# A change to a kernel

A Trainium2 kernel in Tile. Each change is traced through the code before it is run; then its result is given, and at the end why.

## The inputs

From the reference program:

~~~python
D_MODEL = 1024
BATCH = 1
SEQ = 256
DEPTH = 1
GRID_W = 64
CTX_LEN = 256
HEAD_DIM = 64
EPS = 1e-6
ATTN_HEADS = 8
ATTN_KV_HEADS = 2
ATTN_GROUP = ATTN_HEADS // ATTN_KV_HEADS
ATTN_WIDTH = ATTN_HEADS * HEAD_DIM
ATTN_KV_WIDTH = ATTN_KV_HEADS * HEAD_DIM
Q_BLOCK = 128
ROPE_THETA = 10000.0
HYENA_WIDTH = 256
HYENA_ORDER = 2
HYENA_SHORT = 3
HYENA_BANDS = 16
HYENA_POS_DIM = 1 + 2 * HYENA_BANDS
HYENA_FILTER_HIDDEN = 64
HYENA_DECAY_TARGET = 1e-2
HYENA_FAST_DECAY = 0.3
HYENA_SLOW_DECAY = 1.5
RWKV_HEADS = 4
RWKV_WIDTH = RWKV_HEADS * HEAD_DIM
RWKV_DECAY_RANK = 64
RWKV_ICLR_RANK = 64
RWKV_GATE_RANK = 128
RWKV_GN_EPS = 64e-5
RWKV_SPLITS = (RWKV_WIDTH, RWKV_WIDTH, RWKV_WIDTH, 2 * RWKV_DECAY_RANK, 2 * RWKV_ICLR_RANK, RWKV_GATE_RANK)
RWKV_PROJ = 3 * RWKV_WIDTH + 2 * RWKV_DECAY_RANK + 2 * RWKV_ICLR_RANK + RWKV_GATE_RANK
LRU_WIDTH = 256
LRU_BLOCKS = 4
LRU_BLOCK = LRU_WIDTH // LRU_BLOCKS
LRU_CONV = 4
LRU_C = 8.0
N_BRANCH = 4
N_GROUPS = 4
~~~

## The kernel

This version passes the check below. Parts that the changes do not touch are left out, as marked.

~~~python
import math
from contextlib import ExitStack
import numpy as np
import concourse.bass as bass
import concourse.tile as tile
from concourse import mybir
from concourse._compat import with_exitstack
F32 = mybir.dt.float32
F32R = mybir.dt.float32r
I32 = mybir.dt.int32
AF = mybir.ActivationFunctionType
ALU = mybir.AluOpType
AX = mybir.AxisListType
PSUM = bass.MemoryType.PSUM
D = 1024
S = 256
EPS = 1e-6
NE = 16
NSTAT = 2
RANK = [(0, 0, 128), (1, 0, 128), (2, 0, 96), (3, 0, 64), (3, 64, 64), (4, 0, 64), (4, 64, 64), (5, 0, 64),
        (2, 96, 32), (5, 64, 32), (5, 96, 32), (6, 0, 32), (6, 32, 32), (6, 64, 32)]
NGRP = NSTAT + 1 + max(g for g, _, _ in RANK)
assert len(RANK) == NE - NSTAT
NGRP += NGRP % 2
_PV = {}
def _pv_layout():
    off = 0
    for name, n in (
        ("c", 8), ("cc", 8), ("ada_b", 48), ("q_norm", 1), ("k_norm", 1),
        ("hcw", 18), ("hcb", 6), ("fb1", 1), ("fb2", 1), ("skip", 4),
        ("mu", 18), ("w0", 4), ("a0", 4), ("k_k", 2), ("k_a", 2), ("r_k", 2),
        ("ln_w", 2), ("ln_b", 2), ("lcw", 8), ("lcb", 2), ("lba", 4), ("lbx", 4), ("lam", 4),
    ):
        _PV[name] = (off, n)
        off += n
    return off
_NPV = _pv_layout()
def _cols(v):
    return np.ascontiguousarray(v.reshape(-1, 128).T)
def _pack_params(i):
    z = np.zeros(64, np.float32)
    parts = [
        _cols(i["c"]), _cols(i["c_ctx"]), _cols(i["ada_b"]),
        _cols(np.concatenate([i["q_norm"].ravel()] * 2)), _cols(np.concatenate([i["k_norm"].ravel()] * 2)),
        _cols(i["hy_conv_w"]), _cols(i["hy_conv_b"]),
        _cols(np.concatenate([z, i["hy_fb1"].ravel()])), _cols(np.concatenate([i["hy_fb2"].ravel(), z])),
        _cols(i["hy_skip"]), _cols(i["rw_mu"]), _cols(i["rw_w0"]), _cols(i["rw_a0"]),
        _cols(i["rw_k_k"]), _cols(i["rw_k_a"]), _cols(i["rw_r_k"]), _cols(i["rw_ln_w"]), _cols(i["rw_ln_b"]),
        _cols(i["lru_conv_w"]), _cols(i["lru_conv_b"]), _cols(i["lru_ba"]), _cols(i["lru_bx"]), _cols(i["lru_lambda"]),
    ]
    return np.ascontiguousarray(np.concatenate(parts, axis=1), dtype=np.float32)
_CN = {}
_CN_OFF = [0]
def _consts():
    outs = ([], [], [])
    def add(name, a, g=0):
        a = np.asarray(a, np.float32)
        if a.shape[0] < 128:
            a = np.concatenate([a, np.zeros((128 - a.shape[0],) + a.shape[1:], np.float32)])
        a = a.reshape(128, -1)
        _CN[name] = (sum(b.shape[1] for b in outs[g]), a.shape[1])
        outs[g].append(a)
    def add2(name, a):
        add(name, a, 1)
    def add3(name, a):
        add(name, a, 2)
# ... lines 67 to 75 left out
    _FEAT = np.ascontiguousarray(feat.T, dtype=np.float32)
# ... lines 77 to 82 left out
    sT = np.zeros((64, 256))
# ... lines 84 to 87 left out
        sT[d] = -sn[:, a, f] if h == 0 else sn[:, a, f]
# ... lines 89 to 114 left out
    tt = np.arange(64)
# ... lines 116 to 126 left out
    row = lambda v: np.broadcast_to(np.asarray(v, np.float32), (128, len(v)))
# ... lines 128 to 133 left out
    rb, rc = np.zeros(NE), np.zeros(NE)
    for r, (g, o, n) in enumerate(RANK):
        rb[r], rc[r] = 128 * (NSTAT + g) + o, n
# ... lines 137 to 139 left out
_CONST, _CONSTH, _CONSTL = _consts()
T_Q, T_K, T_V, T_HY, T_R, T_RK, T_RV, T_W1, T_A1, T_G1, T_LG, T_LX, T_GT = (
    0, 4, 5, 6, 12, 14, 16, 18, 19, 20, 21, 23, 25)
def _tile_w_in(w):
    w = w.reshape(D, 7296)
    q = w[:, :512].reshape(D, 2, 4, 64).transpose(0, 2, 1, 3).reshape(D, 512)
    w = np.concatenate([q, w[:, 512:]], 1)
    return np.ascontiguousarray(w.reshape(8, 128, 57, 128).transpose(2, 1, 0, 3).reshape(57, 128, 1024))
def _tile_ada(w):
    return np.ascontiguousarray(w.reshape(8, 128, 12, 512).transpose(2, 1, 0, 3).reshape(12, 128, 4096))
def _blockdiag(i):
    out = np.zeros((128, 2, 2, 2, 128), np.float32)
    for a, name in enumerate(("lru_wa", "lru_wx")):
        w = i[name].reshape(2, 4, 64, 64)
        for d in range(2):
            for n in range(4):
                h = n % 2
                out[h * 64:h * 64 + 64, a, d, n // 2, h * 64:h * 64 + 64] = w[d, n]
    return out.reshape(128, 1024)
def _attn_rows(w):
    return np.ascontiguousarray(w.reshape(2, 4, 64, D).transpose(1, 0, 2, 3).reshape(512, D))
def _filter_pack(i):
    out = np.zeros((128, 1024), np.float32)
    out[:64] = i["hy_f3"].reshape(64, 1024)
    out[64:97, :256] = _FEAT
    out[64:97, 256:320] = i["hy_f1"].reshape(33, 64)
    out[64:128, 320:384] = i["hy_f2"].reshape(64, 64)
    return out
# ... lines 168 to 171 left out
        "ada": _tile_ada(i["ada_w"]), "w_in": _tile_w_in(i["w_in"]),
# ... lines 173 to 185 left out
class _Slots:
    def __init__(self, tc):
        self.tc = tc
        self.tag_of = {}
        self.last = {}
    def tile(self, pool, shape, dt, name, tag=None, bufs=1):
        tag = tag or name
        t = pool.tile(shape, dt, name=name, tag=tag, bufs=bufs)
        self.tag_of[t.tensor.name] = (pool.name, tag)
        return t
    def note(self, o, ins):
        n = getattr(getattr(o, "tensor", None), "name", None)
        key = self.tag_of.pop(n, None)
        if key is None:
            return
        if key in self.last:
            self.tc.add_manual_dep(ins.ins, self.last[key].ins.name, mybir.DependencyInfo(
                mybir.DependencyClass.NoSync, mybir.DependencyReason.SCHED_ONLY), reason="slots in order")
        self.last[key] = ins
class _Eng:
    def __init__(self, eng, slots):
        self._e, self._s = eng, slots
    def __getattr__(self, n):
        f = getattr(self._e, n)
        def g(*a, **k):
            r = f(*a, **k)
            self._s.note(k["out"] if "out" in k else a[0], r)
            if k.get("accum_out") is not None:
                self._s.note(k["accum_out"], r)
            return r
        return g
def body(ctx, tc, I, out, dbg=None, upto=None):
    nc = tc.nc
    P = 128
    dbg = dbg or {}
    slots = _Slots(tc)
    V, A, G, T, SP = (_Eng(e, slots) for e in (nc.vector, nc.scalar, nc.gpsimd, nc.tensor, nc.sync))
    mul, add, sub = ALU.mult, ALU.add, ALU.subtract
    def tap(name, ap):
        if name in dbg:
            nc.sync.dma_start(dbg[name], ap)
    def pool(name, stack, side="left", space=None):
        k = {"space": space} if space else {"side": side}
        return stack.enter_context(tc.tile_pool(name=name, bufs=1, **k))
    cp = pool("const", ctx)
    sy, sw, smix, sps = (ctx.enter_context(ExitStack()) for _ in range(4))
    yp = pool("branches", sy)
    wp = pool("wstream", sw)
    mp = pool("mix", smix, side="right")
    ps = pool("psum", sps, space=PSUM)
    RAW, HI = 2, 3
    B2, B4, O2, O4 = 19, 3, 6, 2
    def alloc(pool_, shape, tag, bufs, dt=F32):
        def f(name, dt=dt):
            return slots.tile(pool_, [P] + shape, dt, name, tag, bufs)
        return f
    b2, b4, b8 = alloc(mp, [512], "b2", B2), alloc(mp, [32, 32], "b4", B4), alloc(mp, [32, 64], "b8", 2)
    o2, o4 = alloc(mp, [512], "o2", O2), alloc(mp, [1024], "o4", O4)
    pj_, mm_, mo_ = alloc(ps, [512], "pj", 2), alloc(ps, [512], "mm", 4), alloc(ps, [512], "mo", 2)
    def pj():
        return pj_("pj")
    def mm():
        return mm_("mm")
    def mo():
        return mo_("mo")
    def act(o, i, f=AF.Copy, **k):
        A.activation(out=o, in_=i, func=f, **k)
    def stt(o, a, s, b, op0=mul, op1=add, eng=V):
        eng.scalar_tensor_tensor(out=o, in0=a, scalar=s, in1=b, op0=op0, op1=op1)
    def ts(o, a, s1, s2=None, op0=mul, op1=add, eng=V):
        if s2 is None:
            eng.tensor_scalar(out=o, in0=a, scalar1=s1, scalar2=None, op0=op0)
        else:
            eng.tensor_scalar(out=o, in0=a, scalar1=s1, scalar2=s2, op0=op0, op1=op1)
    def tt(o, a, b, op=mul, eng=V):
        eng.tensor_tensor(out=o, in0=a, in1=b, op=op)
    def cpy(o, i):
        V.tensor_copy(out=o, in_=i)
    def red(o, i, op=add):
        V.tensor_reduce(out=o, in_=i, axis=AX.X, op=op)
    def mmul(o, l, r, start=True, stop=True, shared=False):
        T.matmul(out=o, lhsT=l, rhs=r, start=start, stop=stop, skip_group_check=shared)
    def small(name, shape, bufs=1, p_=cp, dt=F32):
        return slots.tile(p_, [P] + shape, dt, name, name, bufs)
    NCA = 258
# ... lines 271 to 274 left out
    xin = slots.tile(mp, [P, 4, D], F32, "xin", "b16", 1)
    A.dma_start(xin[:, 0:2], I["ctx"].rearrange("(a p) d -> p a d", p=P))
    A.dma_start(xin[:, 2:4], I["x"].rearrange("(a p) d -> p a d", p=P))
    hfp, hydx, dft = b4("hfp"), b4("hydx"), b4("dft")
    hfp, hydx, dft = (q.rearrange("p a b -> p (a b)") for q in (hfp, hydx, dft))
# ... lines 280 to 282 left out
    A.dma_start(cst[:, NCA:], I["cst"][:, NCA:])
    def pc(name):
        o, n = _PV[name]
        return pv[:, o:o + n]
    def cn(name):
        o, n = _CN[name]
        return cst[:, o:o + n]
    ident = cn("ident")
    def tr(o, i):
        T.transpose(out=o, in_=i, identity=ident[:i.shape[0], :i.shape[0]])
    def rsqrt(y, x, tag=""):
        act(y, x, AF.Sqrt)
        V.reciprocal(out=y, in_=y)
        t = small("rsq" + tag, [16], 1)[:, :x.free_size()]
        tt(t, y, y)
        tt(t, t, x)
        ts(t, t, -0.5, 1.5)
        tt(y, y, t)
    def head_rsqrt(sqs, scale, eps, n, psa, big, tag):
        na = n // 128
        nt = len(sqs)
        pn = psa()
        for i, sq in enumerate(sqs):
            for a in range(na):
                c = (i * na + a) * 2
                mmul(pn[:, c:c + 2], sq[:, a * 128:(a + 1) * 128], cn("blk2"))
        k = 2 * nt * na
        x, y = small("hrx" + tag, [16])[:, :k], small("hry" + tag, [16])[:, :k]
        ts(x, pn[:, :k], scale, eps)
        rsqrt(y, x, tag)
        yb = big("hrb")
        if len(yb.shape) == 3:
            yb = yb.rearrange("p a b -> p (a b)")
        yb = yb.rearrange("p (k h d) -> p k h d", h=2, d=64)[:, :k // 2]
        cpy(yb, y.rearrange("p (a h) -> p a h", h=2).unsqueeze(3).to_broadcast([P, k // 2, 2, 64]))
        r = []
        for i in range(nt):
            pb = psa()
            for a in range(na):
                mmul(pb[:, a * 128:(a + 1) * 128], yb[:, i * na + a].rearrange("p h d -> p (h d)"), ident)
            r.append(pb[:, :n])
        return r
    sT = small("sT", [8, 32])
    V.memset(sT, 0.0)
    th = small("th", [16])
    act(th, pv[:, 0:16], AF.Tanh, scale=0.5)
    ts(th, th, 0.5, 0.5)
    tt(sT[:, :, 0:2], pv[:, 0:16].rearrange("p (v j) -> p j v", v=2), th.rearrange("p (v j) -> p j v", v=2))
    adaT = small("adaT", [48, 2])
    def rawt():
        return slots.tile(wp, [P, 1024], F32, "raw", "raw", RAW)
    def ada_block(b, psa):
        pa = psa()
        for q in range(4):
            w = rawt()
            SP.dma_start(w, I["ada"][b, :, q * 1024:(q + 1) * 1024])
            for jj in range(2):
                j = 2 * q + jj
                for g in range(4):
                    mmul(pa[32 * g:32 * g + 32, :128], sT[:, j, :],
                         w[:, jj * 512 + g * 128:jj * 512 + g * 128 + 128], j == 0, j == 7)
        row = small("arow", [128])
        act(row, pa[:, :128])
        pt = psa()
        tr(pt[:, :128], row)
        tt(adaT[:, 4 * b:4 * b + 4, :], pt[:, :128].rearrange("p (g r) -> p g r", r=32)[:, :, 0:2],
           pc("ada_b")[:, 4 * b:4 * b + 4].unsqueeze(2).to_broadcast([P, 4, 2]), add)
    ss, rs = small("ss", [4]), small("rs", [4])
    for a in range(4):
        junk = b8("junk").rearrange("p a b -> p (a b)")[:, :D]
        act(junk, xin[:, a], AF.Square, accum_out=ss[:, a:a + 1])
    ts(ss, ss, 1.0 / D, EPS)
# ... lines 355 to 357 left out
    for b in range(4):
        ada_block(b, mm)
    sc1 = small("sc1", [8, 2])
    ts(sc1, adaT[:, 8:16, :], 1.0, None, add)
    hcx = [[slots.tile(wp, [P, 8, 256], F32R, f"h{s_}{q}", f"h{s_}{q}", 1) for q in range(2)] for s_ in range(2)]
    for j in range(8):
        pt = mm()
        for a in range(4):
            tr(pt[:, a * 128:(a + 1) * 128], xin[:, a, j * 128:(j + 1) * 128])
        h = b2("hf").rearrange("p (a b) -> p a b", a=2)
        for s_ in range(2):
            v = 1 - s_
            act(h[:, s_], pt[:, s_ * 256:(s_ + 1) * 256], AF.Identity, scale=sc1[:, j, v:v + 1], bias=adaT[:, j, v:v + 1])
            cpy(hcx[s_][0][:, j], h[:, s_])
            tt(hcx[s_][1][:, j], h[:, s_], hcx[s_][0][:, j].bitcast(F32), sub, eng=G if s_ == 0 else V)
    ones = small("ones", [128])
    V.memset(ones, 1.0)
    MAGIC = 12582912.0
    def sine(o, p, b, rows):
        a_ = b2("sin")[rows]
        a, k = a_[:, :256], a_[:, 256:]
        ts(a, p, b, None, add)
        ts(k, a, 1.0 / (2 * math.pi), MAGIC)
        ts(k, k, MAGIC, None, sub)
        stt(a, k, -6.28125, a)
        stt(a, k, -(2 * math.pi - 6.28125), a)
        ts(a, a, 3.1415925, -3.1415925, ALU.min, ALU.max)
        act(o, a, AF.Sin)
    lo_, hi_ = slice(0, 64), slice(64, 128)
    hh = b2("hh")
    pf = mm()
    mmul(pf[hi_, :256], hfp[64:97, 256:320], hfp[64:97, 0:256])
    sine(hh[hi_, :256], pf[hi_, :256], pc("fb1")[hi_], hi_)
    pf = mm()
    mmul(pf[lo_, :256], hfp[hi_, 320:384], hh[hi_, :256])
    sine(hh[lo_, :256], pf[lo_, :256], pc("fb2")[lo_], lo_)
    hdec = hydx[:, 0:512].rearrange("p (a c) -> p a c", a=2)
    dft3 = dft.rearrange("p (a f) -> p a f", a=2)
    dfx = hydx[:, 512:1024].rearrange("p (a f) -> p a f", a=2)
    spec = slots.tile(yp, [P, 2, 5, 256], F32, "spec", "spec", 1)
    for o in range(2):
        hsd = b8("hsd").rearrange("p (q a d) t -> p q a (d t)", q=2, a=2).rearrange("p q a (d c) -> p q a d c", d=2)
        hn, sd = hsd[:, 0], hsd[:, 1]
        pt = mm()
        for a in range(2):
            pf = mm()
            mmul(pf, hh[lo_, a * 128:a * 128 + 128], hfp[lo_, o * 512:(o + 1) * 512])
            tt(hn[:, a], pf.rearrange("p (d c) -> p d c", d=2), hdec[:, a:a + 1].to_broadcast([P, 2, 256]))
            ab = b2("hab")
            act(ab, hn[:, a].rearrange("p d c -> p (d c)"), AF.Abs)
            mmul(pt, ones, ab, a == 0, a == 1)
        V.memset(hn[0:1, 0, 1], 0.0)
        rc = b2("hrc")
        act(rc[:, 256:], pt[:, :256])
        tt(rc[:, 256:], pt[:, 256:], rc[:, 256:], add)
        V.reciprocal(out=rc[:, :256], in_=rc[:, 256:])
        rb = rc[:, :256].unsqueeze(1).to_broadcast([P, 2, 256])
        tt(sd[:, 0], hn[:, :, 0], hn[:, :, 1], add, eng=G)
        tt(sd[:, 1], hn[:, :, 0], hn[:, :, 1], sub, eng=G)
        pA, pC, pD = mm(), mm(), mm()
        for f in range(2):
            for a in range(2):
                mmul(pA[:, f * 256:f * 256 + 256], dft3[:, a, f * 128:f * 128 + 128], sd[:, 0, a], a == 0, a == 1)
            for a in range(2):
                mmul(pC[:, f * 256:f * 256 + 256], dfx[:, a, 0:128] if f == 0 else dft3[:, a, 384:512], sd[:, 1, a], a == 0, a == 1)
        for a in range(2):
            mmul(pD[:, :256], dfx[:, a, 128:256], sd[:, 0, a], a == 0, a == 1)
        tt(spec[:, o, 0:2], pA.rearrange("p (f c) -> p f c", f=2), rb)
        tt(spec[:, o, 2:4], pC.rearrange("p (f c) -> p f c", f=2), rb)
        tt(spec[:, o, 4], pD[:, :256], rc[:, :256])
    cnt = [0]
    def split(w, hf):
        hi = slots.tile(wp, [P, 512], F32R, "whi", "whi", HI)
        lo = slots.tile(wp, [P, 512], F32R, "wlo", "wlo", HI)
        w = w[:, hf * 512:hf * 512 + 512]
        act(hi, w)
        cnt[0] += 1
        tt(lo, w, hi.bitcast(F32), sub, eng=G if cnt[0] % 3 else V)
        return hi, lo
    def proj(tile_i, both):
        w = rawt()
        SP.dma_start(w, I["w_in"][tile_i])
        p = pj()
        for hf in range(2):
            hi, lo = split(w, hf)
            for s_ in ((0, 1) if both else (1,)):
                o = p[:, s_ * 256:(s_ + 1) * 256] if both else p[:, 0:256]
                for jj in range(4):
                    j = 4 * hf + jj
                    ws = slice(jj * 128, (jj + 1) * 128)
                    mmul(o, hi[:, ws], hcx[s_][0][:, j], j == 0 and s_ == (0 if both else 1), False, both)
                    mmul(o, hi[:, ws], hcx[s_][1][:, j], False, False, both)
                    mmul(o, lo[:, ws], hcx[s_][0][:, j], False, j == 7, both)
        return p if both else p[:, 0:256]
# ... lines 452 to 455 left out
    def shift_mix(o, p, m, n):
        o3 = o.rearrange("p (n t) -> p n t", n=n)
        p3 = p.rearrange("p (n t) -> p n t", n=n)
        act(o, p, AF.Copy, scale=muc[:, m:m + 1])
        stt(o3[:, :, 1:], p3[:, :, :-1], mu[:, m:m + 1], o3[:, :, 1:])
        stt(o3[:, :, :-1], p3[:, :, 1:], mu[:, 9 + m:10 + m], o3[:, :, :-1])
    rwa = b2("rwa")
    rw2, ra2 = rwa[:, :256], rwa[:, 256:]
    rg2 = slots.tile(mp, [P, 256], F32, "rg2", "rg2", 1)
# ... lines 465 to 482 left out
    for i in range(2):
        shift_mix(vT[i], proj(T_RV + i, True), 4 + i, 2)
    sqs = []
    for i in range(2):
        act(kk[i], kT[i], AF.Copy, scale=pc("k_k")[:, i:i + 1])
        sq = b2("sq")
        act(sq, kk[i], AF.Square)
        sqs.append(sq)
    for i, pb in enumerate(head_rsqrt(sqs, 1.0, 1e-12, 512, mm, b4, "r")):
        tt(kk[i], pb, kk[i])
    rT = [slots.tile(mp, [P, 256], F32, f"rT{i}", f"rT{i}", 1) for i in range(2)]
    for i in range(2):
        shift_mix(rT[i], proj(T_R + i, False), i, 1)
    gs = slots.tile(mp, [P, 256], F32, "gs", "gs", 1)
# ... lines 497 to 499 left out
    RtT = [[slots.tile(mp, [P, 256], F32, f"rt{d}{i}", f"rt{d}{i}", 1) for i in range(2)] for d in range(2)]
    fch = [slots.tile(mp, [P, 2, 8], F32, f"f{d}", f"f{d}", 1) for d in range(2)]
    kds = [slots.tile(mp, [P, 256], F32, f"kds{i}", f"kds{i}", 1) for i in range(2)]
    Xs = slots.tile(mp, [P, 32, 2, 64], F32, "Xs", "b16", 1)
    QX = b8("QX").rearrange("p (d h i t q) s -> p d h i t q s", d=2, i=2, h=2, t=2)
    AT1 = slots.tile(mp, [P, 16, 32], F32, "AT1", "at1", 1)
# ... lines 506 to 508 left out
    def natural(src, name, big, psa, n=4):
        o = big(name).rearrange("p (a c) -> p a c", a=4)
        pb = psa()
        for a in range(n):
            tr(pb[:, a * 128:(a + 1) * 128], src[:, a * 128:(a + 1) * 128])
        act(o.rearrange("p a c -> p (a c)"), pb)
        return o
    Vn = [natural(vT[i], f"Vn{i}", b2, mm) for i in range(2)]
    vX = [slots.tile(mp, [P, 256], F32, f"vX{i}", f"vX{i}", 1) for i in range(2)]
# ... lines 518 to 520 left out
    for i in range(2):
        for d in range(2):
# ... lines 523 to 528 left out
            L = b2("L")
# ... lines 530 to 604 left out
        rows = slice(32 * q, 32 * q + 32)
        V.transpose(out=Lq[rows], in_=Xs[rows, :, 0, 32 * (q % 2):32 * (q % 2) + 32].rearrange("p m t -> p t m"))
# ... lines 607 to 612 left out
    VA, VB = b4("VA"), b4("VB")
    V.transpose(out=VA.rearrange("p m i -> p i m"), in_=Xq)
    V.transpose(out=VB.rearrange("p m c -> p c m"), in_=Xq.rearrange("p i c -> p c i"))
    TT = b8("TT")
# ... lines 617 to 646 left out
    py = [mm()[:, :256].rearrange("p (i t s) -> p i t s", i=2, t=2) for c in range(2)]
    ydone = [0, 0]
    for step in range(8):
        st = []
        for d in range(2):
# ... lines 652 to 663 left out
            zs = slots.tile(mp, [P, 2, 128], F32, "zs", "zs", 2)
# ... lines 665 to 667 left out
        for d, c8, t_, c, cs_, m0, zs in st:
# ... lines 669 to 673 left out
            Us = slots.tile(mp, [P, 2, 128], F32, "Us", "Us", 2)
            act(Us[cs_].rearrange("p i v -> p (i v)"), pu[cs_, :256])
            us.append(Us)
        for (d, c8, t_, c, cs_, m0, zs), Us in zip(st, us):
            old = St[d]
            if step < 7:
# ... lines 680 to 688 left out
                s1 = slots.tile(mp, [P, 2, 128], F32, f"St{d}", f"St{d}", 2)
# ... lines 690 to 724 left out
    yrw = slots.tile(yp, [P, 2, 256], F32, "yrw", "yrw", 1)
# ... lines 726 to 742 left out
    V.reciprocal(out=l2, in_=l2)
# ... lines 744 to 757 left out
    ylr = slots.tile(yp, [P, 2, 256], F32, "ylr", "ylr", 1)
# ... lines 759 to 762 left out
        act(xc, p, AF.Identity, scale=lcw[:, 2 + i:3 + i], bias=pc("lcb")[:, i:i + 1])
# ... lines 764 to 810 left out
    def rope(x):
        pr = mo()[:, :256]
        mmul(pr, rot, x)
        t = o2("rop")[:, :256]
        tt(t, pr, rps)
        tt(x, x, rpc, eng=G)
        tt(x, x, t, add, eng=G)
    rope(kf[:, 256:])
    vs = o2("vs")
    act(vs, proj(T_V, True))
    vn = natural(vs, "vn", o2, mo)
    yat = slots.tile(yp, [P, 4, 256], F32, "yat", "yat", 1)
    for i in range(4):
        p = proj(T_Q + i, False)
        qs = o2("qf")
        q_, sq = qs[:, :256], qs[:, 256:]
        act(sq, p, AF.Square)
        act(q_, p, AF.Copy, scale=pc("q_norm"))
        pq = mo()
        for a in range(2):
            mmul(pq[:, a * 2:a * 2 + 2], sq[:, a * 128:a * 128 + 128], cn("blk2"))
# ... lines 832 to 859 left out
        po = mo()
# ... lines 861 to 866 left out
    dft3 = o4("dft").rearrange("p (a f) -> p a f", a=2)
    idf = o4("idft").rearrange("p (f t) -> p f t", f=4)
    A.dma_start(dft3.rearrange("p a f -> p (a f)"), I["csth"][:, 0:1024])
    A.dma_start(idf.rearrange("p f t -> p (f t)"), I["csth"][:, 2048:3072])
    z6 = [o2(f"z{q}").rearrange("p (i t) -> p i t", i=2) for q in range(3)]
    hcw = pc("hcw")
    for c in range(6):
        p = proj(T_HY + c, False)
        z = z6[c // 2][:, c % 2]
        act(z, p, AF.Identity, scale=hcw[:, 6 + c:7 + c], bias=pc("hcb")[:, c:c + 1])
        stt(z[:, 1:], p[:, :-1], hcw[:, c:c + 1], z[:, 1:])
        stt(z[:, :-1], p[:, 1:], hcw[:, 12 + c:13 + c], z[:, :-1])
    yhy = slots.tile(yp, [P, 2, 256], F32, "yhy", "yhy", 1)
    y = z6[0]
    for o in range(2):
        pt = mo()
# ... lines 883 to 892 left out
        R_, I_ = (q.rearrange("p (f c) -> p f c", f=2) for q in (pR, pI))
        s0, t0 = o2("s0").rearrange("p (f c) -> p f c", f=2), o2("t0").rearrange("p (f c) -> p f c", f=2)
        tt(s0, R_, spec[:, o, 0:2])
        tt(t0, I_, spec[:, o, 2:4])
        tt(s0, s0, t0, sub, eng=G)
# ... lines 898 to 901 left out
        tt(s1, s1, t1, add, eng=G)
        sp = (s0, s1)
        pO = mo()
        for i in range(2):
            for f in range(4):
                mmul(pO[:, i * 256:i * 256 + 256], sp[f // 2][:, f % 2, i * 128:i * 128 + 128], idf[:, f], f == 0, f == 3)
        yo = yhy if o else o2("hy1").rearrange("p (i t) -> p i t", i=2)
        for i in range(2):
            stt(yo[:, i], y[:, i], pc("skip")[:, 2 * o + i:2 * o + i + 1], pO[:, i * 256:i * 256 + 256])
        tt(yo, yo, z6[1 + o], eng=G)
        y = yo
    tap("hy", yhy)
    for b in range(4, 12):
        ada_block(b, mo)
    smix.close()
    MA = 5
    post = pool("post", ctx, side="right")
    moeA = pool("moeA", ctx, side="right")
    smg = ctx.enter_context(ExitStack())
    mg = pool("merge", smg, side="right")
    m8 = alloc(mg, [2048], "m8", 4, F32R)
    rowB = slots.tile(post, [P, 4, D], F32, "rowB", "rowB", 1)
    for v in range(4):
        for hf in range(2):
            vb = slots.tile(mg, [P, 4, 128], F32, "vb", "vb", 2)
            t0 = 16 + v * 8 + hf * 4
            cpy(vb, adaT[:, t0:t0 + 4, 0:1].to_broadcast([P, 4, 128]))
            pb = mo()
            for a in range(4):
                mmul(pb[:, a * 128:a * 128 + 128], vb[:, a], ident)
            act(rowB[:, v, hf * 512:hf * 512 + 512], pb, AF.Identity, bias=1.0 if v == 2 else 0.0)
    x2 = slots.tile(post, [P, 2, D], F32, "x2", "x2", 1)
    A.dma_start(x2, I["x"].rearrange("(a p) d -> p a d", p=P))
    late = slots.tile(post, [P, _CONSTL.shape[1]], F32, "cstl", "cstl", 1)
    A.dma_start(late, I["cstl"])
    def cl(name):
        o, n = _CN[name]
        return late[:, o:o + n]
    mT = slots.tile(mg, [P, 8, 256], F32, "mT", "mT", 1)
    k0 = {0: 0, 1: 4, 2: 6, 3: 8}
    for n_, (br, yb, nk) in enumerate(((3, ylr, 2), (1, yhy, 2), (0, yat, 4), (2, yrw, 2))):
        yh, yl, wh, wl = [], [], [], []
        for k2 in range(nk // 2):
            a = slots.tile(mg, [P, 512], F32R, "yh", "yh", 2)
            b = slots.tile(mg, [P, 512], F32R, "yl", "yl", 2)
            src = yb[:, 2 * k2:2 * k2 + 2].rearrange("p k t -> p (k t)")
            cpy(a, src)
            tt(b, src, a.bitcast(F32), sub)
            u, v = (m8(n).rearrange("p (k c) -> p k c", k=2) for n in ("wbh", "wbl"))
# ... lines 951 to 960 left out
        for m in range(8):
            pg = proj(T_GT + 8 * br + m, False)
            tg = slots.tile(mg, [P, 256], F32, "tg", "tg", 2)
            act(tg, pg, AF.Tanh, scale=0.5)
            pb = mo()[:, :256]
            ms = slice(m * 128, m * 128 + 128)
            for k in range(nk):
                mmul(pb, wh[k][:, ms], yh[k], k == 0, False)
                mmul(pb, wh[k][:, ms], yl[k], False, False)
                mmul(pb, wl[k][:, ms], yh[k], False, k == nk - 1)
            if n_ == 0:
                stt(mT[:, m], tg, 1.0, pb, add, mul)
            else:
                stt(tg, tg, 1.0, pb, add, mul)
                tt(mT[:, m], mT[:, m], tg, add, eng=G)
    tap("mT", mT)
    mh, ml = (m8(n).rearrange("p (k c) -> p k c", k=8) for n in ("mh", "ml"))
    pw = [mm() for _ in range(4)]
    for j in range(8):
        cpy(mh[:, j], mT[:, j])
        tt(ml[:, j], mT[:, j], mh[:, j].bitcast(F32), sub)
        w = rawt()
        SP.dma_start(w, I["w_out"][j * 128:(j + 1) * 128, :])
        for hf in range(2):
            hi, lo = split(w, hf)
            for a in range(2):
                as_ = slice(a * 128, a * 128 + 128)
                o = pw[2 * a + hf]
                mmul(o, mh[:, j, as_], hi, j == 0, False)
                mmul(o, ml[:, j, as_], hi, False, False)
                mmul(o, mh[:, j, as_], lo, False, j == 7)
    for a in range(2):
        for hf in range(2):
            hs = slice(hf * 512, hf * 512 + 512)
            t = slots.tile(mg, [P, 512], F32, "xo", "xo", 2)
            stt(t, pw[2 * a + hf], 0.5, rowB[:, 0, hs], mul, mul)
            tt(x2[:, a, hs], x2[:, a, hs], t, add)
    tap("x2", x2)
    smg.close()
    sw.close()
# ... lines 1001 to 1005 left out
    def hb():
        return hb_("hb")
    def mb():
        return mb_("mb")
    g8 = alloc(p2, [2048], "g8", 2)
    h2 = g8("h2").rearrange("p (a d) -> p a d", a=2)
    sx, rx = small("sx", [2]), small("rx", [2])
    h2h, h2l = (slots.tile(p2, [P, 2, 8, 128], F32R, n, n, 1) for n in ("h2h", "h2l"))
    for a in range(2):
        act(h2[:, a], x2[:, a], AF.Square, accum_out=sx[:, a:a + 1])
    ts(sx, sx, 1.0 / D, EPS)
    rsqrt(rx, sx)
    for a in range(2):
        for hf in range(2):
            hs = slice(hf * 512, hf * 512 + 512)
            stt(h2[:, a, hs], x2[:, a, hs], rx[:, a:a + 1], rowB[:, 2, hs], mul, mul)
            tt(h2[:, a, hs], h2[:, a, hs], rowB[:, 1, hs], add, eng=G)
    h2T = g8("h2T").rearrange("p (j t) -> p j t", j=8)
    for j2 in range(4):
        pt = mb()
        for jj in range(2):
            for a in range(2):
                tr(pt[:, jj * 256 + a * 128:jj * 256 + a * 128 + 128], h2[:, a, 2 * j2 + jj::8])
# ... lines 1029 to 1047 left out
    def first_max(x, name):
        mx, e, oh = small(name + "m", [2, 1], 1, p2), small(name + "e", [2, 4], 1, p2), small(name + "o", [2, 4], 1, p2)
        red(mx, x, ALU.max)
        tt(e, x, mx.to_broadcast([P, 2, 4]), ALU.is_equal)
        stt(e, e, -16.0, io4, mul, add)
        ix = small(name + "i", [2, 1], 1, p2)
        red(ix, e, ALU.min)
        tt(oh, e, ix.to_broadcast([P, 2, 4]), ALU.is_equal)
        return mx, oh
# ... lines 1057 to 1062 left out
    V.reciprocal(out=gv, in_=gv)
# ... lines 1064 to 1075 left out
    V.reciprocal(out=m1, in_=m1)
# ... lines 1077 to 1115 left out
    lt_, slot = small("late", [2, 16], 1, p2), small("slot", [2, 16], 1, p2)
# ... lines 1117 to 1123 left out
    NP = NGRP // 2
# ... lines 1125 to 1129 left out
    red(ovm, ovf, ALU.max)
    ts(ovm, ovm, 0.0, None, ALU.max)
    cpy(ovi[:, 0:1], ovm)
    tap("s12", s12)
    tap("eid", eidf)
    moeB = pool("moeB", ctx)
    MB = 6
    wn = [0]
    def wtile():
        wn[0] += 1
        if wn[0] <= NSTAT * 6 and wn[0] > MA or (wn[0] > NSTAT * 6 and wn[0] % (MA + MB) >= MA):
            return slots.tile(moeB, [P, 2048], F32, "wB", "wB", MB)
        return slots.tile(moeA, [P, 2048], F32, "wA", "wA", MA)
    def wload(name, e, half):
        w = wtile()
        src = I[name]
        src = src[e] if isinstance(e, int) else src[bass.ds(e, 1)].rearrange("a d n -> (a d) n")
        j = src.shape[0] // 128
        src = src.rearrange("(p j) n -> p j n", j=j)
        jj = j // 2
        SP.dma_start(w.rearrange("p (j n) -> p j n", j=jj), src[:, half * jj:(half + 1) * jj])
        return w
# ... lines 1152 to 1156 left out
    def eid(e):
        if isinstance(e, int):
            return e
        if e not in regs:
            r = e[1]
            regs[e] = nc.values_load(eidi[0:1, r:r + 1], engines=[mybir.EngineType.SP], min_val=0, max_val=NE - 1,
                                     skip_runtime_bounds_check_because="sum over a one-hot of 16 experts")
        return regs[e]
    def subs(o, n):
        if n == 96:
            return [(o, 64), (o + 64, 32)]
        return [(o, n)]
    def gather(gp):
        Dh = slots.tile(p2, [P, 2, 256], F32R, "Dh", "Dh", 2)
        Dw = slots.tile(p2, [P, 2, 256], F32, "Dw", "Dw", 2)
        t = slots.tile(p2, [P, 2, 256], F32, "Dt", "Dt", 1)
        for a in range(2):
            ts(t[:, a], cl("iota"), sg[:, a, 0, gp:gp + 1], None, ALU.is_equal)
            stt(Dh[:, a], cl("iota"), sg[:, a, 1, gp:gp + 1], t[:, a], ALU.is_equal, add)
        for a in range(2):
            ts(t[:, a], t[:, a], w12[:, a, 0:1])
            ts(Dw[:, a], cl("iota"), sg[:, a, 1, gp:gp + 1], w12[:, a, 1:2], ALU.is_equal, mul)
            tt(Dw[:, a], Dw[:, a], t[:, a], add, eng=G)
        gT = g8("gT").rearrange("p (j s) -> p j s", j=8)
        for j2 in range(4):
            pg = mb()
            for jj in range(2):
                o = pg[:, jj * 256:jj * 256 + 256]
                j = 2 * j2 + jj
                for a in range(2):
                    mmul(o, h2h[:, a, j], Dh[:, a], a == 0, False)
                    mmul(o, h2l[:, a, j], Dh[:, a], False, a == 1)
            (act if j2 % 2 else cpy)(gT[:, 2 * j2:2 * j2 + 2].rearrange("p j s -> p (j s)"), pg)
        return gT, Dw
    def expert_group(g, gT, Dw):
# ... lines 1192 to 1205 left out
        rows = slice(0, used)
        a_ = slots.tile(p2, [P, 512], F32, "act", "act", 2)
        act(a_[rows], ph[0][rows], AF.Silu)
        tt(a_[rows], a_[rows], ph[1][rows])
        pt = mb()
        for j in range(4):
            tr(pt[:, j * 128:j * 128 + used], a_[rows, j::4])
        aT = slots.tile(p2, [P, 4, 128], F32, "aT", "aT", 2)
# ... lines 1214 to 1219 left out
        DT = slots.tile(p2, [P, 256], F32R, "DT", "DT", 2)
# ... lines 1221 to 1231 left out
        yh, yl = (slots.tile(p2, [P, 1024], F32R, n, n, 2) for n in ("yeh", "yel"))
        for hf in range(2):
            hs = slice(hf * 512, hf * 512 + 512)
            yw = slots.tile(p2, [P, 512], F32, "yw", "yw", 2)
# ... lines 1236 to 1239 left out
    def scatter(ys_):
        for a in range(2):
            as_ = slice(a * 128, a * 128 + 128)
            for hf in range(2):
                hs = slice(hf * 512, hf * 512 + 512)
                po = mb()
                n = len(ys_)
                for q, (yh, yl, DT, rows) in enumerate(ys_):
                    mmul(po, DT[rows, as_], yh[rows, hs], q == 0, False)
                    mmul(po, DT[rows, as_], yl[rows, hs], False, q == n - 1)
                t = slots.tile(p2, [P, 512], F32, "sct", "sct", 2)
                tt(t, po, rowB[:, 3, hs])
                tt(x2[:, a, hs], x2[:, a, hs], t, add, eng=G)
    for gp in range(NP):
        gT, Dw = gather(gp)
# ... lines 1255 to 1261 left out
    with tc.If(over > 0):
        slots.last.clear()
        cwl, ct = small("cwl", [2, 16], 1, p2), small("cwt", [2, 16], 1, p2)
# ... lines 1265 to 1269 left out
        for a in range(2):
            hs_ = slots.tile(p2, [P, 8, 128], F32, "yeh", "yeh", 2)
# ... lines 1272 to 1277 left out
        for e in range(NE):
            w13 = [[wload(name, e, half) for half in range(2)] for name in ("w1", "w3")]
            w2_ = [wload("w2", e, half) for half in range(2)]
            for a in range(2):
# ... lines 1282 to 1288 left out
                a_ = slots.tile(p2, [P, 512], F32, "act", "act", 2)
# ... lines 1290 to 1294 left out
                aT = slots.tile(p2, [P, 4, 128], F32, "aT", "aT", 2)
                act(aT.rearrange("p j s -> p (j s)"), pt)
                for hf in range(2):
                    hs = slice(hf * 512, hf * 512 + 512)
                    po = mb()
                    for j in range(4):
                        o = (j % 2) * 1024 + hf * 512
                        mmul(po, aT[:, j], w2_[j // 2][:, o:o + 512], j == 0, j == 3)
                    t = slots.tile(p2, [P, 512], F32, "sct", "sct", 2)
                    stt(t, po, cwl[:, a, e:e + 1], rowB[:, 3, hs], mul, mul)
                    tt(x2[:, a, hs], x2[:, a, hs], t, add)
        for a in range(2):
            SP.dma_start(ov[:, a], x2[:, a])
@with_exitstack
def tile_hybrid_mixers_moe(ctx: ExitStack, tc: tile.TileContext, inputs, out):
    body(ctx, tc, inputs, out)
def kernel(**inputs):
# ... lines 1312 to 1316 left out
    for name, a in prepare(inputs).items():
        a = np.ascontiguousarray(a)
        arrays[f"in_{name}_dram"] = a
        aps[name] = nc.dram_tensor(f"in_{name}_dram", a.shape, mybir.dt.from_np(a.dtype), kind="ExternalInput").ap()
    out = nc.dram_tensor("out_0_dram", (S, D), F32, kind="ExternalOutput").ap()
# ... lines 1322 to 1326 left out
~~~

## The check

Each version is built for the chip and then run in the instruction-level simulator with its race detector on. The run must end, and the outputs must be finite and agree with the reference within bounds. A version can fail by a data race, a semaphore race, a deadlock, NaN or inf, wrong values, a read of memory that it has not written, or a refusal by the build. The simulator fills memory that was never written with NaN and refuses most reads of bytes that still belong to an earlier tile. Tile gives a tile its slot at its first write; tiles of one tag take their slots in the order in which the code first writes them, while other ready work may be reordered; a deadlock over slots is found when the kernel is built.

## Change 1, to the kernel above

~~~diff
--- before.py
+++ after.py
@@ -17,8 +17,8 @@
 EPS = 1e-6
 NE = 16
 NSTAT = 2
-RANK = [(0, 0, 128), (1, 0, 128), (2, 0, 96), (3, 0, 64), (3, 64, 64), (4, 0, 64), (4, 64, 64), (5, 0, 64),
-        (2, 96, 32), (5, 64, 32), (5, 96, 32), (6, 0, 32), (6, 32, 32), (6, 64, 32)]
+RANK = [(1, 0, 128), (3, 0, 128), (5, 0, 96), (0, 0, 64), (0, 64, 64), (4, 0, 64), (4, 64, 64), (6, 0, 64),
+        (6, 64, 64), (5, 96, 32), (2, 0, 32), (2, 32, 32), (2, 64, 32), (2, 96, 32)]
 NGRP = NSTAT + 1 + max(g for g, _, _ in RANK)
 assert len(RANK) == NE - NSTAT
 NGRP += NGRP % 2
@@ -229,11 +229,13 @@
         return stack.enter_context(tc.tile_pool(name=name, bufs=1, **k))
     cp = pool("const", ctx)
     sy, sw, smix, sps = (ctx.enter_context(ExitStack()) for _ in range(4))
+    keep = pool("keep", ctx)
     yp = pool("branches", sy)
     wp = pool("wstream", sw)
     mp = pool("mix", smix, side="right")
     ps = pool("psum", sps, space=PSUM)
     RAW, HI = 2, 3
+    MA, MB = 7, 4
     B2, B4, O2, O4 = 19, 3, 6, 2
     def alloc(pool_, shape, tag, bufs, dt=F32):
         def f(name, dt=dt):
@@ -322,6 +324,8 @@
                 mmul(pb[:, a * 128:(a + 1) * 128], yb[:, i * na + a].rearrange("p h d -> p (h d)"), ident)
             r.append(pb[:, :n])
         return r
+    ones = small("ones", [128])
+    V.memset(ones, 1.0)
     sT = small("sT", [8, 32])
     V.memset(sT, 0.0)
     th = small("th", [16])
@@ -347,6 +351,31 @@
         tr(pt[:, :128], row)
         tt(adaT[:, 4 * b:4 * b + 4, :], pt[:, :128].rearrange("p (g r) -> p g r", r=32)[:, :, 0:2],
            pc("ada_b")[:, 4 * b:4 * b + 4].unsqueeze(2).to_broadcast([P, 4, 2]), add)
+    rowB = [None, None]
+    def row(v):
+        return rowB[v // 2][:, v % 2]
+    def ada_rows():
+        for q in range(2):
+            rowB[q] = slots.tile(keep, [P, 2, D], F32, f"rowB{q}", f"h0{q}", 1)
+        for b in range(4, 12):
+            v = (b - 4) // 2
+            acc = row(v)[:, (b % 2) * 512:(b % 2) * 512 + 512]
+            for g in range(4):
+                ts(acc[:, g * 128:g * 128 + 128], ident, pc("ada_b")[:, 4 * b + g:4 * b + g + 1], eng=G)
+            for q in range(4):
+                w = rawt()
+                SP.dma_start(w, I["ada"][b, :, q * 1024:(q + 1) * 1024])
+                for jj in range(2):
+                    stt(acc, w[:, jj * 512:jj * 512 + 512], sT[:, 2 * q + jj, 0:1], acc)
+                if q == 3:
+                    pa = mo()
+                    mmul(pa, ones, acc)
+                    act(acc, pa, AF.Identity, bias=1.0 if v == 2 else 0.0)
+                yield
+    rows_left = ada_rows()
+    def ada_step(n=1):
+        for _ in range(n):
+            next(rows_left, None)
     ss, rs = small("ss", [4]), small("rs", [4])
     for a in range(4):
         junk = b8("junk").rearrange("p a b -> p (a b)")[:, :D]
@@ -359,7 +388,7 @@
         ada_block(b, mm)
     sc1 = small("sc1", [8, 2])
     ts(sc1, adaT[:, 8:16, :], 1.0, None, add)
-    hcx = [[slots.tile(wp, [P, 8, 256], F32R, f"h{s_}{q}", f"h{s_}{q}", 1) for q in range(2)] for s_ in range(2)]
+    hcx = [[slots.tile(wp if s_ else keep, [P, 8, 256], F32R, f"h{s_}{q}", f"h{s_}{q}", 1) for q in range(2)] for s_ in range(2)]
     for j in range(8):
         pt = mm()
         for a in range(4):
@@ -370,61 +399,6 @@
             act(h[:, s_], pt[:, s_ * 256:(s_ + 1) * 256], AF.Identity, scale=sc1[:, j, v:v + 1], bias=adaT[:, j, v:v + 1])
             cpy(hcx[s_][0][:, j], h[:, s_])
             tt(hcx[s_][1][:, j], h[:, s_], hcx[s_][0][:, j].bitcast(F32), sub, eng=G if s_ == 0 else V)
-    ones = small("ones", [128])
-    V.memset(ones, 1.0)
-    MAGIC = 12582912.0
-    def sine(o, p, b, rows):
-        a_ = b2("sin")[rows]
-        a, k = a_[:, :256], a_[:, 256:]
-        ts(a, p, b, None, add)
-        ts(k, a, 1.0 / (2 * math.pi), MAGIC)
-        ts(k, k, MAGIC, None, sub)
-        stt(a, k, -6.28125, a)
-        stt(a, k, -(2 * math.pi - 6.28125), a)
-        ts(a, a, 3.1415925, -3.1415925, ALU.min, ALU.max)
-        act(o, a, AF.Sin)
-    lo_, hi_ = slice(0, 64), slice(64, 128)
-    hh = b2("hh")
-    pf = mm()
-    mmul(pf[hi_, :256], hfp[64:97, 256:320], hfp[64:97, 0:256])
-    sine(hh[hi_, :256], pf[hi_, :256], pc("fb1")[hi_], hi_)
-    pf = mm()
-    mmul(pf[lo_, :256], hfp[hi_, 320:384], hh[hi_, :256])
-    sine(hh[lo_, :256], pf[lo_, :256], pc("fb2")[lo_], lo_)
-    hdec = hydx[:, 0:512].rearrange("p (a c) -> p a c", a=2)
-    dft3 = dft.rearrange("p (a f) -> p a f", a=2)
-    dfx = hydx[:, 512:1024].rearrange("p (a f) -> p a f", a=2)
-    spec = slots.tile(yp, [P, 2, 5, 256], F32, "spec", "spec", 1)
-    for o in range(2):
-        hsd = b8("hsd").rearrange("p (q a d) t -> p q a (d t)", q=2, a=2).rearrange("p q a (d c) -> p q a d c", d=2)
-        hn, sd = hsd[:, 0], hsd[:, 1]
-        pt = mm()
-        for a in range(2):
-            pf = mm()
-            mmul(pf, hh[lo_, a * 128:a * 128 + 128], hfp[lo_, o * 512:(o + 1) * 512])
-            tt(hn[:, a], pf.rearrange("p (d c) -> p d c", d=2), hdec[:, a:a + 1].to_broadcast([P, 2, 256]))
-            ab = b2("hab")
-            act(ab, hn[:, a].rearrange("p d c -> p (d c)"), AF.Abs)
-            mmul(pt, ones, ab, a == 0, a == 1)
-        V.memset(hn[0:1, 0, 1], 0.0)
-        rc = b2("hrc")
-        act(rc[:, 256:], pt[:, :256])
-        tt(rc[:, 256:], pt[:, 256:], rc[:, 256:], add)
-        V.reciprocal(out=rc[:, :256], in_=rc[:, 256:])
-        rb = rc[:, :256].unsqueeze(1).to_broadcast([P, 2, 256])
-        tt(sd[:, 0], hn[:, :, 0], hn[:, :, 1], add, eng=G)
-        tt(sd[:, 1], hn[:, :, 0], hn[:, :, 1], sub, eng=G)
-        pA, pC, pD = mm(), mm(), mm()
-        for f in range(2):
-            for a in range(2):
-                mmul(pA[:, f * 256:f * 256 + 256], dft3[:, a, f * 128:f * 128 + 128], sd[:, 0, a], a == 0, a == 1)
-            for a in range(2):
-                mmul(pC[:, f * 256:f * 256 + 256], dfx[:, a, 0:128] if f == 0 else dft3[:, a, 384:512], sd[:, 1, a], a == 0, a == 1)
-        for a in range(2):
-            mmul(pD[:, :256], dfx[:, a, 128:256], sd[:, 0, a], a == 0, a == 1)
-        tt(spec[:, o, 0:2], pA.rearrange("p (f c) -> p f c", f=2), rb)
-        tt(spec[:, o, 2:4], pC.rearrange("p (f c) -> p f c", f=2), rb)
-        tt(spec[:, o, 4], pD[:, :256], rc[:, :256])
     cnt = [0]
     def split(w, hf):
         hi = slots.tile(wp, [P, 512], F32R, "whi", "whi", HI)
@@ -497,6 +471,59 @@
     shift_mix(gs, proj(T_G1, False), 8, 1)
     act(gs, gs, AF.Tanh, scale=0.5)
     ts(gs, gs, 0.5, 0.5)
+    MAGIC = 12582912.0
+    def sine(o, p, b, rows):
+        a_ = b2("sin")[rows]
+        a, k = a_[:, :256], a_[:, 256:]
+        ts(a, p, b, None, add)
+        ts(k, a, 1.0 / (2 * math.pi), MAGIC)
+        ts(k, k, MAGIC, None, sub)
+        stt(a, k, -6.28125, a)
+        stt(a, k, -(2 * math.pi - 6.28125), a)
+        ts(a, a, 3.1415925, -3.1415925, ALU.min, ALU.max)
+        act(o, a, AF.Sin)
+    lo_, hi_ = slice(0, 64), slice(64, 128)
+    hh = b2("hh")
+    pf = mm()
+    mmul(pf[hi_, :256], hfp[64:97, 256:320], hfp[64:97, 0:256])
+    sine(hh[hi_, :256], pf[hi_, :256], pc("fb1")[hi_], hi_)
+    pf = mm()
+    mmul(pf[lo_, :256], hfp[hi_, 320:384], hh[hi_, :256])
+    sine(hh[lo_, :256], pf[lo_, :256], pc("fb2")[lo_], lo_)
+    hdec = hydx[:, 0:512].rearrange("p (a c) -> p a c", a=2)
+    dft3 = dft.rearrange("p (a f) -> p a f", a=2)
+    dfx = hydx[:, 512:1024].rearrange("p (a f) -> p a f", a=2)
+    spec = slots.tile(mp, [P, 2, 5, 256], F32, "spec", "spec", 1)
+    for o in range(2):
+        hsd = b8("hsd").rearrange("p (q a d) t -> p q a (d t)", q=2, a=2).rearrange("p q a (d c) -> p q a d c", d=2)
+        hn, sd = hsd[:, 0], hsd[:, 1]
+        pt = mm()
+        for a in range(2):
+            pf = mm()
+            mmul(pf, hh[lo_, a * 128:a * 128 + 128], hfp[lo_, o * 512:(o + 1) * 512])
+            tt(hn[:, a], pf.rearrange("p (d c) -> p d c", d=2), hdec[:, a:a + 1].to_broadcast([P, 2, 256]))
+            ab = b2("hab")
+            act(ab, hn[:, a].rearrange("p d c -> p (d c)"), AF.Abs)
+            mmul(pt, ones, ab, a == 0, a == 1)
+        V.memset(hn[0:1, 0, 1], 0.0)
+        rc = b2("hrc")
+        act(rc[:, 256:], pt[:, :256])
+        tt(rc[:, 256:], pt[:, 256:], rc[:, 256:], add)
+        V.reciprocal(out=rc[:, :256], in_=rc[:, 256:])
+        rb = rc[:, :256].unsqueeze(1).to_broadcast([P, 2, 256])
+        tt(sd[:, 0], hn[:, :, 0], hn[:, :, 1], add, eng=G)
+        tt(sd[:, 1], hn[:, :, 0], hn[:, :, 1], sub, eng=G)
+        pA, pC, pD = mm(), mm(), mm()
+        for f in range(2):
+            for a in range(2):
+                mmul(pA[:, f * 256:f * 256 + 256], dft3[:, a, f * 128:f * 128 + 128], sd[:, 0, a], a == 0, a == 1)
+            for a in range(2):
+                mmul(pC[:, f * 256:f * 256 + 256], dfx[:, a, 0:128] if f == 0 else dft3[:, a, 384:512], sd[:, 1, a], a == 0, a == 1)
+        for a in range(2):
+            mmul(pD[:, :256], dfx[:, a, 128:256], sd[:, 0, a], a == 0, a == 1)
+        tt(spec[:, o, 0:2], pA.rearrange("p (f c) -> p f c", f=2), rb)
+        tt(spec[:, o, 2:4], pC.rearrange("p (f c) -> p f c", f=2), rb)
+        tt(spec[:, o, 4], pD[:, :256], rc[:, :256])
     RtT = [[slots.tile(mp, [P, 256], F32, f"rt{d}{i}", f"rt{d}{i}", 1) for i in range(2)] for d in range(2)]
     fch = [slots.tile(mp, [P, 2, 8], F32, f"f{d}", f"f{d}", 1) for d in range(2)]
     kds = [slots.tile(mp, [P, 256], F32, f"kds{i}", f"kds{i}", 1) for i in range(2)]
@@ -822,6 +849,7 @@
     yat = slots.tile(yp, [P, 4, 256], F32, "yat", "yat", 1)
     for i in range(4):
         p = proj(T_Q + i, False)
+        ada_step()
         qs = o2("qf")
         q_, sq = qs[:, :256], qs[:, 256:]
         act(sq, p, AF.Square)
@@ -872,6 +900,7 @@
     hcw = pc("hcw")
     for c in range(6):
         p = proj(T_HY + c, False)
+        ada_step()
         z = z6[c // 2][:, c % 2]
         act(z, p, AF.Identity, scale=hcw[:, 6 + c:7 + c], bias=pc("hcb")[:, c:c + 1])
         stt(z[:, 1:], p[:, :-1], hcw[:, c:c + 1], z[:, 1:])
@@ -911,25 +940,12 @@
         tt(yo, yo, z6[1 + o], eng=G)
         y = yo
     tap("hy", yhy)
-    for b in range(4, 12):
-        ada_block(b, mo)
     smix.close()
-    MA = 5
     post = pool("post", ctx, side="right")
     moeA = pool("moeA", ctx, side="right")
     smg = ctx.enter_context(ExitStack())
     mg = pool("merge", smg, side="right")
     m8 = alloc(mg, [2048], "m8", 4, F32R)
-    rowB = slots.tile(post, [P, 4, D], F32, "rowB", "rowB", 1)
-    for v in range(4):
-        for hf in range(2):
-            vb = slots.tile(mg, [P, 4, 128], F32, "vb", "vb", 2)
-            t0 = 16 + v * 8 + hf * 4
-            cpy(vb, adaT[:, t0:t0 + 4, 0:1].to_broadcast([P, 4, 128]))
-            pb = mo()
-            for a in range(4):
-                mmul(pb[:, a * 128:a * 128 + 128], vb[:, a], ident)
-            act(rowB[:, v, hf * 512:hf * 512 + 512], pb, AF.Identity, bias=1.0 if v == 2 else 0.0)
     x2 = slots.tile(post, [P, 2, D], F32, "x2", "x2", 1)
     A.dma_start(x2, I["x"].rearrange("(a p) d -> p a d", p=P))
     late = slots.tile(post, [P, _CONSTL.shape[1]], F32, "cstl", "cstl", 1)
@@ -938,8 +954,22 @@
         o, n = _CN[name]
         return late[:, o:o + n]
     mT = slots.tile(mg, [P, 8, 256], F32, "mT", "mT", 1)
+    mh = ml = pw = None
+    def w_out_part(j):
+        cpy(mh[:, j], mT[:, j])
+        tt(ml[:, j], mT[:, j], mh[:, j].bitcast(F32), sub)
+        w = rawt()
+        SP.dma_start(w, I["w_out"][j * 128:(j + 1) * 128, :])
+        for hf in range(2):
+            hi, lo = split(w, hf)
+            for a in range(2):
+                as_ = slice(a * 128, a * 128 + 128)
+                o = pw[2 * a + hf]
+                mmul(o, mh[:, j, as_], hi, j == 0, False)
+                mmul(o, ml[:, j, as_], hi, False, False)
+                mmul(o, mh[:, j, as_], lo, False, j == 7)
     k0 = {0: 0, 1: 4, 2: 6, 3: 8}
-    for n_, (br, yb, nk) in enumerate(((3, ylr, 2), (1, yhy, 2), (0, yat, 4), (2, yrw, 2))):
+    for n_, (br, yb, nk) in enumerate(((3, ylr, 2), (2, yrw, 2), (0, yat, 4), (1, yhy, 2))):
         yh, yl, wh, wl = [], [], [], []
         for k2 in range(nk // 2):
             a = slots.tile(mg, [P, 512], F32R, "yh", "yh", 2)
@@ -960,6 +990,7 @@
                 wl.append(v[:, k_])
         for m in range(8):
             pg = proj(T_GT + 8 * br + m, False)
+            ada_step()
             tg = slots.tile(mg, [P, 256], F32, "tg", "tg", 2)
             act(tg, pg, AF.Tanh, scale=0.5)
             pb = mo()[:, :256]
@@ -972,28 +1003,19 @@
                 stt(mT[:, m], tg, 1.0, pb, add, mul)
             else:
                 stt(tg, tg, 1.0, pb, add, mul)
-                tt(mT[:, m], mT[:, m], tg, add, eng=G)
+                tt(mT[:, m], mT[:, m], tg, add, eng=V if n_ == 3 else G)
+            if n_ == 3:
+                if m == 0:
+                    mh, ml = (m8(n).rearrange("p (k c) -> p k c", k=8) for n in ("mh", "ml"))
+                    pw = [mm() for _ in range(4)]
+                w_out_part(m)
+    ada_step(32)
     tap("mT", mT)
-    mh, ml = (m8(n).rearrange("p (k c) -> p k c", k=8) for n in ("mh", "ml"))
-    pw = [mm() for _ in range(4)]
-    for j in range(8):
-        cpy(mh[:, j], mT[:, j])
-        tt(ml[:, j], mT[:, j], mh[:, j].bitcast(F32), sub)
-        w = rawt()
-        SP.dma_start(w, I["w_out"][j * 128:(j + 1) * 128, :])
-        for hf in range(2):
-            hi, lo = split(w, hf)
-            for a in range(2):
-                as_ = slice(a * 128, a * 128 + 128)
-                o = pw[2 * a + hf]
-                mmul(o, mh[:, j, as_], hi, j == 0, False)
-                mmul(o, ml[:, j, as_], hi, False, False)
-                mmul(o, mh[:, j, as_], lo, False, j == 7)
     for a in range(2):
         for hf in range(2):
             hs = slice(hf * 512, hf * 512 + 512)
             t = slots.tile(mg, [P, 512], F32, "xo", "xo", 2)
-            stt(t, pw[2 * a + hf], 0.5, rowB[:, 0, hs], mul, mul)
+            stt(t, pw[2 * a + hf], 0.5, row(0)[:, hs], mul, mul)
             tt(x2[:, a, hs], x2[:, a, hs], t, add)
     tap("x2", x2)
     smg.close()
@@ -1018,8 +1040,8 @@
     for a in range(2):
         for hf in range(2):
             hs = slice(hf * 512, hf * 512 + 512)
-            stt(h2[:, a, hs], x2[:, a, hs], rx[:, a:a + 1], rowB[:, 2, hs], mul, mul)
-            tt(h2[:, a, hs], h2[:, a, hs], rowB[:, 1, hs], add, eng=G)
+            stt(h2[:, a, hs], x2[:, a, hs], rx[:, a:a + 1], row(2)[:, hs], mul, mul)
+            tt(h2[:, a, hs], h2[:, a, hs], row(1)[:, hs], add, eng=G)
     h2T = g8("h2T").rearrange("p (j t) -> p j t", j=8)
     for j2 in range(4):
         pt = mb()
@@ -1133,7 +1155,6 @@
     tap("s12", s12)
     tap("eid", eidf)
     moeB = pool("moeB", ctx)
-    MB = 6
     wn = [0]
     def wtile():
         wn[0] += 1
@@ -1248,7 +1269,7 @@
                     mmul(po, DT[rows, as_], yh[rows, hs], q == 0, False)
                     mmul(po, DT[rows, as_], yl[rows, hs], False, q == n - 1)
                 t = slots.tile(p2, [P, 512], F32, "sct", "sct", 2)
-                tt(t, po, rowB[:, 3, hs])
+                tt(t, po, row(3)[:, hs])
                 tt(x2[:, a, hs], x2[:, a, hs], t, add, eng=G)
     for gp in range(NP):
         gT, Dw = gather(gp)
@@ -1301,7 +1322,7 @@
                         o = (j % 2) * 1024 + hf * 512
                         mmul(po, aT[:, j], w2_[j // 2][:, o:o + 512], j == 0, j == 3)
                     t = slots.tile(p2, [P, 512], F32, "sct", "sct", 2)
-                    stt(t, po, cwl[:, a, e:e + 1], rowB[:, 3, hs], mul, mul)
+                    stt(t, po, cwl[:, a, e:e + 1], row(3)[:, hs], mul, mul)
                     tt(x2[:, a, hs], x2[:, a, hs], t, add)
         for a in range(2):
             SP.dma_start(ov[:, a], x2[:, a])
~~~

### Trace

1. Hunks in order.
- `RANK`: expert slots move between groups; rank 8 grows from 32 to 64 rows.
- New pool `keep` on `ctx`, opened before `yp`. `MA, MB = 7, 4` replaces 5, 6 (tags `wA`, `wB`).
- The `ones` memset moves up.
- New generator `ada_rows`: `rowB[q]`, [P, 2, 1024] F32 in `keep`, tag `h0{q}`, bufs 1; it uses tag `raw` and PSUM tag `mo`.
- `hcx[0][q]` moves from `wp` to `keep`, tag `h0{q}`.
- The Hyena filter block moves after `gs`; `spec` goes from `yp` to `mp`; tags `b2`, `b4`, `b8`, `mm`.
- `ada_step()` is added after `proj` in the Q, Hyena and merge loops.
- `ada_block(4..11)` and the old `rowB` build are removed.
- Merge order becomes branches 3, 2, 0, 1; `w_out_part(m)` runs inside `n_ == 3` (`m8`, `mm`, `raw`, `whi`, `wlo`).
- `rowB[:, v]` reads become `row(v)`.

2. `RANK`. There are 14 entries, equal to NE − NSTAT. The largest group is 6, so NGRP = 9, rounded to 10, as before. Group 0: 0–63, 64–127. Groups 1 and 3: 128 rows. Group 2: four of 32. Group 4: two of 64. Group 5: 0–95, 96–127. Group 6: two of 64. No rows overlap, and each 64-row piece starts at 0 or 64. Sizes by rank are 128, 128, 96, six of 64, five of 32, each at least the old size, so overflow is no more likely. `expert_group` and `_consts` are partly left out.

3. Does `rowB[q]` take the `h0{q}` slot while `hcx[0][q]` is still needed? Both are 8192 bytes per partition. The generator first runs after `proj(T_Q + 0, False)`. In `proj`, `hcx[0]` is read only when `both` is true; the last printed such call is `act(vs, proj(T_V, True))`, before the Q loop. The printed later calls (`T_Q`, `T_HY`, `T_GT`) all pass `False` and read `hcx[1]`. The first write to `rowB[0]`, the GpSimd `ts`, waits only for work that stands earlier in the code. No cycle forms. `rowB[1]` is first written at b = 8, later still.

4. Value of `acc`. Take b = 4: v = 0, `row(0)` = `rowB[0][:, 0]`, columns 0–511. The four `ts` write acc[p, g·128 + c] = ident[p, c]·ada_b[p, 16 + g], covering all 512 columns before the first read. Each `stt` adds w[p, col]·sT[p, j, 0], j = 2q + jj = 0..7. By `_tile_ada`, quarter q holds j = 2q and 2q + 1, 512 columns each, with input row j·128 + p. `sT[:, j, 0]` is the `c` half. `mmul(pa, ones, acc)` sums over partitions: Σ_j Σ_p w·s plus ada_b[c, 16 + g], on every partition. The old build read `adaT[:, 16 + 8v + 4hf + a, 0]`, that is block b = 4 + 2v + hf, the same mapping. b = 8: v = 2, `rowB[1][:, 0]`, bias 1.0. b = 11: v = 3, `rowB[1][:, 1]`, columns 512–1023. The values agree up to the order of the sum.

5. Operands. The `ts` on GpSimd reads `cst` and `pv` and writes `rowB`, all SBUF; the Trainium skill, "PSUM — Partial Sum Buffer", bars GpSimd only from PSUM. The `stt` has two SBUF inputs and a pointer scalar, all starting at partition 0. The matmul has 512 fp32 columns, one bank, start and stop both set. `act(acc, pa)` overwrites the matmul's operand; Tile orders it through `pa`. `ones` is now written before its readers.

6. Step count. The generator yields 8 × 4 = 32 times. Q gives steps 1–4 (b = 4), Hyena steps 5–10 (b = 5, then b = 6 quarters 0 and 1), merge n_ = 0 gives 11–18, n_ = 1 gives 19–26, n_ = 2 with m = 0..5 gives 27–32. The q = 3 matmul and `act` precede the 32nd yield. `ada_step(32)` finds nothing left. All `row(v)` reads come later. The generator's tiles that carry over `smix.close()` live in `keep`, `wp`, `ps` and `cp`, which stay open.

7. Can the added `mo()` deadlock (2 slots)? It is taken at steps 4, 8, 12, … 32, right after a `proj`. `pa` is freed by its own `act`. At step 4 (i = 3) the previous `po` and `pq` belong to trip i = 2; lines 832–859 and 861–866 are left out. At step 8 (c = 3) the printed loop holds no `mo` tile. In the merge loop the previous `pb` is read by the `stt` of trip m − 1, earlier in the code. For `raw` (2 slots): the `proj` weight is freed by `split`, the ada weight by two `stt` that need only `acc` and `sT`. Every release depends on earlier code.

8. Moved filter block. `hfp`, `hydx`, `dft` hold all three `b4` slots from their early loads until the filter block reads them. Before the change that block stood ahead of every later `b4` request. Now `head_rsqrt(sqs, 1.0, 1e-12, 512, mm, b4, "r")` stands before it, and `yb = big("hrb")` is a fourth `b4` tile. Its first write, `cpy(yb, ...)`, waits until one of the three is released.

9. Can the filter block finish without that `cpy`? Its tiles carry slot-order edges from `_Slots.note`: each first write of a tag follows the previous first write of that tag. For `mm`, the order is `pn`, then `pb` for i = 0 and 1 in `head_rsqrt`, then the filter's `pf = mm()`. The first write of `pb` is `mmul(pb[...], yb[...], ident)`, which reads `yb`. The filter's first matmul, `mmul(pf[hi_, :256], hfp[64:97, 256:320], hfp[64:97, 0:256])`, must follow that write.
- `hfp` is released after this matmul and the later `pf` ones.
- `hydx` is read by the `tt` on `pf` and by the `pC`, `pD` matmuls.
- `dft` is read by the `pA`, `pC` matmuls.
All three releases need an `mm` tile written after `pb`. `pb` needs `yb`, and `yb` needs one of the three releases. The cycle is closed, on every schedule. The loads stand in lines 280–282, left out; even a different load order leaves `yb` a fourth tile of a three-slot tag, created after the three.

10. Merge. `m8` has 4 slots. n_ = 2 (nk = 4) uses four; n_ = 3 (nk = 2) uses `u`, `v`, and `mh`, `ml` take the other two once n_ = 2 ends. `pw` takes four `mm` banks, each a group from j = 0 to 7; `mT[:, m]` is final before `w_out_part(m)`. This part holds.

11. Space. `spec` (10240 bytes) moves between pools open together; `vb` and the 16 KiB `rowB` leave the right side. `keep` holds 16 KiB to the end, matching the old `rowB`. `moeA` grows by 2 × 8 KiB at merge time, against 16 KiB of `rowB`, 4 KiB of `vb` and 10 KiB of `spec` freed. MA + MB stays 11. No phase grows.

12. Weighing. The new row computation, the `h0{q}` reuse and the merge reorder trace clean. The one fault is certain: `hrb` waits for a `b4` slot held by `hfp`, `hydx` or `dft`, whose readers queue behind `hrb`'s consumer in tag `mm`. The forecast is a deadlock over slots, found when the kernel is built.

Verdict before the run: it deadlocks (chance of passing: 6 in 100).

### Result

The version deadlocked.

~~~text
DeadlockException: Deadlock detected!
Tile hrb_822 (needed by I-823, InstTensorCopy from kernel.py::211) is waiting for a slot of tag 'b4' of pool 'mix' (bufs=3); all of that tag's slots are held by dft_82, hfp_80, hydx_81.
Tile raw_3701 (needed by I-3702, InstDMACopy from kernel.py::211) is waiting for a slot of tag 'raw' (without tag= or offset=, a tile's tag is its name) of pool 'wstream' (bufs=2); all of that tag's slots are held by raw_3693, raw_3697.
If the tiles on a line above must be live at the same time, raise bufs= for their tag or give some of them another tag.
  line 1343, in kernel: with _tile.TileContext(nc) as tc:
~~~

## Trying a fix

Steps 8 and 9 found it: `hrb_822` is step 8's fourth `b4` tile, against `dft_82`, `hfp_80` and `hydx_81`; step 9 closes the cycle. The `raw_3701` line likely follows from it, merge weights waiting for `mg`. `hrb` needs a slot that the filter does not release.

~~~diff
--- before.py
+++ after.py
@@ -463,5 +463,5 @@
         act(sq, kk[i], AF.Square)
         sqs.append(sq)
-    for i, pb in enumerate(head_rsqrt(sqs, 1.0, 1e-12, 512, mm, b4, "r")):
+    for i, pb in enumerate(head_rsqrt(sqs, 1.0, 1e-12, 512, mm, b8, "r")):
         tt(kk[i], pb, kk[i])
     rT = [slots.tile(mp, [P, 256], F32, f"rT{i}", f"rT{i}", 1) for i in range(2)]
~~~

`b8` has two slots, and the printed earlier `junk` tiles are long released. `hrb` flattens to 2048 floats, viewed as 16 blocks of 128, and the first 8 are used. It is released before `hsd` and `QX` need both slots, and no space is added. The remaining risks are the moved filter's `b2` tiles against 19 slots, left-out holders of `b8`, and a fault in the merge that the first one hid. Chance of passing: 80 in 100.

The patched version passed the check.

The run confirms that the cycle is gone: the build ends, and no later deadlock shows in the simulator; the patched version was not run on a chip. The patch cures the fault for the check, with no space and no undone line of the change; `hrb` now shares the two `b8` slots with `hsd`, which gives up some freedom to overlap. The readings of the `raw_3701` line and of the `b8` holders guessed at left-out lines; the pass bears them out only in that no deadlock remains. No other printed call needs mending.

## Why change 1 failed

Two rules decide the case. A tag gives out no more slots than its `bufs`, here `B4 = 3`. Tiles of one tag are first written in code order, which the check's description states and `_Slots.note` enforces with an edge between first writes. A slot wait and such an edge in another tag can therefore close a cycle together.

Before the change, the filter block stood ahead of `head_rsqrt(sqs, 1.0, 1e-12, 512, mm, b4, "r")`, so its `mm` tiles came first and the three early `b4` tiles could be released.

On a chip. The build stops while the instructions are being ordered, so no program exists and nothing reaches a chip.

The trace in hindsight. Steps 8 and 9 decided it and hold. Step 9 allowed for left-out loads; the message confirms that the three early tiles hold the slots.

Step 11 is false in "No phase grows": from `sw.close()` until `moeB` opens, `keep` only matches the old `rowB`, while `moeA` holds 16384 bytes more, or 6144 net if `yp` is still open. The patched version builds with that.

Steps 2, 3 and 7 rested partly on left-out lines. The patched version keeps those changes and passes in the simulator, which settles them for the check, though no run tested them alone. The trace named no second fault, and no run showed one.

To carry over. When a block is moved later, list the tiles loaded early that it alone releases, and count the tiles of the same tag requested in the code it now follows against `bufs`. If the sum exceeds `bufs`, test whether anything that those releases need is ordered behind the extra tile's first write, by data, by the slot order of the same tag or, as here, by that of another tag.
